# Transformer layer with forget-gated paged attention, convolution branch and routed experts

A Trainium2 kernel in Tile, and a series of changes to it. Each change is traced through the code, then its result is given.

The kernel runs attention, a convolution branch and a first normalisation, writes the rows `x1` to `x1d`, and then sends each token to experts out of `NE = 16`, with `CAP = 96` places per expert. For expert `e`, VectorE compares `slot` with `pos` to form one-hots, TensorE turns them into row indices and gates, and `gather` fetches the chosen rows into one of three `xgs` tiles. `x_t` transposes those rows, `up`, `glu` and `h_t` make the hidden activations in three blocks of 32 places, and `down` packs its products into the four 32-row groups of `py`. ScalarE copies `py` with the gates into `y`, and an accumulating scatter through `gix` adds `y` to `acc`; the last `KC = 2` experts are combined by one-hot matmuls instead. Tiles of one tag share slots, and each slot changes hands, and each reader waits, by the tracked accesses to the tiles.

## The inputs

The reference program's inputs, by name, type and shape:

~~~text
x_prompt: float32 [1, 512, 1024]
x_sample: float32 [8, 4, 1024]
cache_k: float32 [1, 20, 128, 8, 64]
cache_v: float32 [1, 20, 128, 8, 64]
cache_logf: float32 [1, 20, 128, 8]
state_conv: float32 [1, 8, 2, 512]
page_table: int32 [8, 2]
w_in: float32 [1, 1024, 5128]
b_f: float32 [1, 8]
conv_w: float32 [1, 3, 512]
w_conv_out: float32 [1, 512, 1024]
w_attn_out: float32 [1, 512, 1024]
w_o: float32 [1, 1024, 1024]
ln1_g: float32 [1, 1024]
ln1_b: float32 [1, 1024]
w_group: float32 [1, 1024, 4]
w_router: float32 [1, 1024, 16]
w1: float32 [1, 16, 1024, 512]
w3: float32 [1, 16, 1024, 512]
w2: float32 [1, 16, 512, 1024]
ln2_g: float32 [1, 1024]
ln2_b: float32 [1, 1024]
~~~

## The kernel

This version passes the check below. Parts that the changes do not touch are left out, as marked.

~~~python
from contextlib import ExitStack
import concourse.bass as bass
import concourse.tile as tile
from concourse import mybir
from concourse._compat import with_exitstack
from concourse.masks import make_identity
import concourse._compat as _compat
def _quiet(msg, *args, **kwargs):
    kwargs.pop("level", None)
_compat.warn_once_per_call_stack = _quiet
_compat.log.warn_once_per_call_stack = _quiet
F32 = mybir.dt.float32
F32R = mybir.dt.float32r
BF = mybir.dt.bfloat16
F16 = mybir.dt.float16
I32 = mybir.dt.int32
AF = mybir.ActivationFunctionType
ALU = mybir.AluOpType
AX = mybir.AxisListType.X
PSUM = bass.MemoryType.PSUM
D = 1024
NPR = 512
NSM = 32
T = NPR + NSM
HT = T // 2
NT = 5
NH = 8
HD = 64
PG = 128
NE = 16
NG = 4
EG = 4
NR = NG + NE
DE = 512
EPS = 1e-5
ALPHA = 2.0 ** 0.25
CAP = 96
BIG = 1.0e30
FAR = 1024.0
NRB = 2
NPRE = 6
UN0 = 2
SB = 3
NE0 = 2
TAIL = """add20 add01 mean0- add11 mean1- add21 mean2- square0- gain0- square1- factor0- offset0- square2- out0s copy30
gain1- factor1- copy31 mean3- square3- offset1- out1a gain2- factor2- copy40 offset2- copy41 out2s mean4- square4- gain3-
factor3- offset3- out3s gain4- factor4- offset_half40 offset_half41"""
WB = 4
KC = 2
ORDER = (4, 0, 1, 2, 3)
RING = ["pre"] * NPRE + ["rawb"] * NRB + ["raw"] * 2 + ["whl"] * 4 + ["half"] * 6
LAG = 2
MID = 4
FIRST = (1, 2, 3, 0, 4)
WARM = 8
DIRECT = (0, 2)
LNP = (1, 3)
ZJOB = 2
WK = (6, 4, 7, 5, 3, 16, 3)
XF = 3
VCUT = (0, 2, 5, 8)
RV = (0,)
QK0 = 5
QK1 = 4
XW = 3
CW = 3
X1Q = "gggaa"
ZPE = (3, 4)
AHEAD = 5
THR0 = 20
YB = 2
NXG = 3
VW = 260
HELD = (13, 14)
GATED = (17, 18, 19, 20, 21)
C_XC, C_BG, C_CG, C_Q, C_K, C_V, C_FG, C_GA, C_GB = 0, 512, 1024, 1536, 2048, 2560, 3072, 3080, 4104
@with_exitstack
def layer_kernel(ctx: ExitStack, tc: tile.TileContext, i_, o_):
# ... lines 79 to 108 left out
    def rows_of(t):
        return 128 if t < 4 else NSM
# ... lines 111 to 113 left out
    const = ctx.enter_context(tc.tile_pool(name="const", bufs=1))
    base_p = ctx.enter_context(tc.tile_pool(name="basep", bufs=1))
    psum = ctx.enter_context(tc.tile_pool(name="psum", bufs=1, space=PSUM))
    ph1 = ExitStack()
    p1 = ph1.enter_context(tc.tile_pool(name="p1", bufs=1))
    pha = ExitStack()
    pa = pha.enter_context(tc.tile_pool(name="pa", bufs=1, side="right"))
    def half(name, shape, dt=F32):
        return base_p.tile(shape, dt, name=name, tag="half", bufs=6)
    def halves_of(name, shape, dt=F32):
        return [half(f"{name}{a}", shape, dt) for a in range(2)]
    def ps_mm(name):
        return psum.tile([128, 2, 512], F32, name=name, tag="mm", bufs=2)
    def ps_s(name):
        return psum.tile([128, 512], F32, name=name, tag="s", bufs=2)
    def ps_t(name):
        return psum.tile([128, 4, 128], F32, name=name, tag="t", bufs=1)
    def ps_o(name):
        return psum.tile([128, 4, 128], F32, name=name, tag="o", bufs=1)
    def ps_4(name):
        return ps_s(name).rearrange("p (a b) -> p a b", a=4)
    def split(src, shape, name, eng=None, rnd=None):
        both = base_p.tile([128, 2] + shape[1:], F32R, name=name + "s", tag="whl", bufs=WB)
        h, l = both[:, 0], both[:, 1]
        if rnd:
            rnd.tensor_copy(h, src)
        else:
            nc.scalar.activation(h, src, AF.Copy)
        (eng or nc.vector).tensor_sub(l, src, h.bitcast(F32))
        return h, l
    def mm3(out, ah, al, bh, bl, first, last):
        mm(out, al, bh, start=first, stop=False)
        mm(out, ah, bl, start=False, stop=False)
        return mm(out, ah, bh, start=False, stop=last)
    onesb = const.tile([128, 128], BF, name="onesb")
    nc.vector.memset(onesb, 1.0)
    def keep_warm(out, n):
        for a in range(n):
            mm(out, onesb, onesb.unsqueeze(1).to_broadcast([128, 4, 128]), start=True, stop=True)
    keep_warm(ps_s("wake"), WARM)
    ident = const.tile([128, 128], F32, name="ident")
    make_identity(nc, ident)
    def f8(name, dt=F32, shape=None):
        return p1.tile(shape or [128, 4, T], dt, name=name, tag="f8", bufs=5)
    def raw_tile(name, w=256):
        return base_p.tile([128, 8, w], F32, name=name, tag="raw", bufs=2)
    def raw_in(c0, name, w=256):
        r = raw_tile(name, w)
        raw_ins.append(nc.sync.dma_start(r, w_in[:, :, c0:c0 + w]))
        return r
    raw_ins = []
    xa = [f8(f"xa{a}", shape=[128, 2, D]) for a in range(3)]
    def x_in(t):
        n = rows_of(t)
        nc.sync.dma_start(xa[t // 2][:n, t % 2], x_p[t * 128:(t + 1) * 128, :] if t < 4 else x_s)
# ... lines 169 to 177 left out
    bfb = pa.tile([128, NH], F32, name="bfb")
    nc.gpsimd.dma_start(bfb, i_["b_f"].to_broadcast([128, NH]))
    cw = p1.tile([128, 3, 4], F32, name="cw")
    nc.gpsimd.dma_start(cw, i_["conv_w"].rearrange("l j (f p) -> p (l j) f", p=128),
                        allow_slow_non_contiguous=True)
    st_sb = p1.tile([16, 512], F32, name="st_sb", tag="stsb")
    nc.gpsimd.dma_start(st_sb, st_rows)
    ptb = pa.tile([128, 16], I32, name="ptb")
    nc.gpsimd.dma_start(ptb, ptab.rearrange("n j -> (n j)").unsqueeze(0).to_broadcast([128, 16]))
    pt16 = pa.tile([16, 1], I32, name="pt16")
    for j in range(2):
        nc.gpsimd.dma_start(pt16[8 * j:8 * j + 8, :], ptab[:, j:j + 1])
    wrr = const.tile([128, 8, NR], F32, name="wrr")
    nc.gpsimd.dma_start(wrr[:, :, :NG], w_g)
    nc.gpsimd.dma_start(wrr[:, :, NG:], w_r)
    gb = const.tile([128, 2, 8], F32, name="gb")
# ... lines 194 to 211 left out
    smp = pa.tile([128, 8, NSM], F32, name="smp")
    sel = const.tile([128, NSM], F32, name="sel")
    halves = [(0, slice(0, HT)), (1, slice(HT, T))]
    def sample_rows(name, smp, w_of, n, part):
        pm = ps_mm(name)
        for i in range(2):
            for c in range(4):
                k = 2 * c + i
                mm(pm[32 * c:32 * c + 32, 0, :n], smp[:, k], w_of(k), start=i == 0, stop=i == 1,
                   skip_group_check=True)
        nc.scalar.activation(part[:, :n], pm[:, 0, :n], AF.Copy)
        mm(pm[:NSM, 1, :n], sel, part[:, :n], start=True, stop=True)
        return pm[:NSM, 1, :n]
    v = pa.tile([128, NT, 512], F32, name="v")
    zf = pa.tile([128, NT, NH], F32, name="zf")
# ... lines 227 to 229 left out
    for un in range(2):
# ... lines 231 to 239 left out
        def w_of(k):
            i = max(i for i in range(3) if cuts[i] <= k)
            return hl[i][0][:, k - cuts[i]], hl[i][1][:, k - cuts[i]]
        for t in (range(NT) if un == 0 else (4, 0, 1, 2, 3)):
            n = rows_of(t)
            if (un, t) == (0, 1):
                with tc.issue_after(xs[1][-1].ins):
                    nc.vector.tensor_reduce(sel, ident.rearrange("p (c j) -> p j c", c=4), axis=AX, op=ALU.add)
            if un == 0 and t + 1 < NT and t:
                xs.append(x_feat(t + 1))
# ... lines 250 to 259 left out
            else:
                part = pa.tile([128, VW], F32, name="vpart", tag="at_t", bufs=2)
                pv = sample_rows("pvs", smp, lambda k: rv[un][:, k], VW, part)
            if un == 0:
                nc.scalar.activation(v[:n, t, :VW], pv, AF.Copy)
            else:
                nc.scalar.activation(v[:n, t, VW:], pv[:, :512 - VW], AF.Copy)
                nc.vector.tensor_add(zf[:n, t], pv[:, 512 - VW:], bfb[:n])
    nc.gpsimd.dma_start(vp_o.rearrange("(t p) c -> p t c", p=128), v[:, :4])
    nc.gpsimd.dma_start(vs_o, v[:NSM, 4])
    zz = zf.rearrange("p t h -> p (t h)")
    lft = pa.tile([128, NT, NH], F32, name="lft")
    def fs(name):
        return pa.tile([128, NT * NH], F32, name=name)
    az, ez, u, lu = fs("az"), fs("ez"), fs("uz"), fs("lu")
    nc.scalar.activation(az, zz, AF.Abs)
    nc.scalar.activation(ez, az, AF.Exp, scale=-1.0)
    nc.vector.tensor_scalar(u, ez, 1.0, None, op0=ALU.add)
    ln_done = nc.scalar.activation(lu, u, AF.Ln)
    wtab = const.tile([128, 1], F32, name="wtab")
    with tc.issue_after(ln_done.ins):
        nc.scalar.activation(wtab, az[:, 0:1], AF.Exp, scale=0.0)
    nc.vector.tensor_scalar(lu, lu, 1e-30, None, op0=ALU.add)
    nc.vector.tensor_scalar(u, u, 1.0, 1e-30, op0=ALU.subtract, op1=ALU.add)
# ... lines 284 to 291 left out
    identb = const.tile([128, 128], BF, name="identb")
    nc.vector.tensor_copy(identb, ident)
    ones = pa.tile([128, 288], F32, name="ones")
    nc.gpsimd.memset(ones, 1.0)
    upto = pa.tile([128, 128], F32, name="upto")
    nc.gpsimd.affine_select(upto, ones[:, :128], pattern=[[1, 128]], compare_op=ALU.is_ge, fill=0.0,
                            base=0, channel_multiplier=-1)
    upto4 = pa.tile([NSM, NSM], F32, name="upto4")
    nc.gpsimd.affine_select(upto4.rearrange("p (n q) -> p n q", q=4),
                            upto[:NSM, :NSM].rearrange("p (n q) -> p n q", q=4), pattern=[[-4, 8], [0, 4]],
                            compare_op=ALU.is_ge, fill=0.0, base=0, channel_multiplier=1)
    cmask = pa.tile([128, 128], BF, name="cmask")
    nc.gpsimd.memset(cmask, 0.0)
    nc.gpsimd.affine_select(cmask, cmask, pattern=[[-1, 128]], compare_op=ALU.is_ge, fill=-BIG,
                            base=0, channel_multiplier=1)
    later = pa.tile([128, 128], F32, name="later")
    nc.gpsimd.affine_select(later, ones[:, :128], pattern=[[-1, 128]], compare_op=ALU.is_gt, fill=0.0,
                            base=0, channel_multiplier=1)
    before = const.tile([128, 128], BF, name="before")
    nc.gpsimd.affine_select(before, ones[:, :128], pattern=[[1, 128]], compare_op=ALU.is_gt, fill=0.0,
                            base=0, channel_multiplier=-1)
    rsel = pa.tile([NH, 4, NH, 4], F32, name="rsel")
    nc.gpsimd.affine_select(rsel, ones[:NH, :128].rearrange("p (a b c) -> p a b c", a=4, b=NH),
                            pattern=[[0, 4], [1, NH], [0, 4]], compare_op=ALU.is_equal, fill=0.0,
                            base=0, channel_multiplier=-1)
    prow = const.tile([128, 1], I32, name="prow")
    nc.gpsimd.iota(prow, pattern=[[0, 1]], base=0, channel_multiplier=1)
    pcol = const.tile([128, 1], F32, name="pcol")
    nc.vector.tensor_copy(pcol, prow)
    slot = const.tile([128, CAP], BF, name="slot")
    nc.gpsimd.iota(slot, pattern=[[1, CAP]], base=1, channel_multiplier=0,
                   allow_small_or_imprecise_dtypes=True)
    rn = pa.tile([128, 2], F32, name="rn")
    rni = pa.tile([128, 2], I32, name="rni")
    nc.vector.tensor_single_scalar(rni[:, 0:1], prow, 5, op=ALU.arith_shift_right)
    nc.vector.tensor_single_scalar(rni[:, 1:2], prow, 3, op=ALU.bitwise_and)
    nc.vector.tensor_copy(rn, rni)
    coln = p1.tile([128, 2, 8, 4], F32, name="coln", tag="trc", bufs=2)
    nc.gpsimd.iota(coln[:, 0], pattern=[[1, 8], [0, 4]], base=0, channel_multiplier=0,
                   allow_small_or_imprecise_dtypes=True)
    nc.gpsimd.iota(coln[:, 1], pattern=[[0, 8], [1, 4]], base=0, channel_multiplier=0,
                   allow_small_or_imprecise_dtypes=True)
    smask = pa.tile([128, 2, 32], BF, name="smask")
    for g in range(2):
        a = p1.tile([128, 32], F32, name="sma", tag="tra", bufs=2)
        b = p1.tile([128, 32], F32, name="smb", tag="trb", bufs=2)
# ... lines 338 to 343 left out
    pgi = pa.tile([128, 16], I32, name="pgi")
# ... lines 345 to 347 left out
    def page(rows, x, slot_):
        nc.gpsimd.indirect_dma_start(out=pages[slot_ // 4][:, slot_ % 4], out_offset=None, in_=rows,
                                     in_offset=bass.IndirectOffsetOnAxis(ap=pgi[:, x:x + 1], axis=0))
    for x in range(8):
        page(ck_rows, x, x)
    def proj_steps(wh, wl, box, name="pj"):
        pm = ps_mm(name)
        for hf, cs in halves:
            for k in range(8):
                mm3(pm[:, hf, :HT], wh[:, k], wl[:, k], xth[k // 4][:, k % 4, cs], xtl[k // 4][:, k % 4, cs], k == 0, k == 7)
                if k == 3:
                    yield
            if hf == 0:
                yield
        box.append(pm[:, :, :HT])
    def proj(wh, wl):
        box = []
        for _ in proj_steps(wh, wl, box):
            pass
        return box[0]
    def h2(ap):
        return ap.rearrange("p (a b) -> p a b", a=2)
    def cols(raw, c, name):
        return split(raw[:, :, c * 128:(c + 1) * 128], [128, 8, 128], name)
    qT, kT = f8("qT"), f8("kT")
    def qk_steps(un):
        raws = [raw_in(c0 + 256 * un, "wqk") for c0 in (C_Q, C_K)]
        for c in range(2):
            for dst, raw, sc in ((qT, raws[0], HD ** -0.5), (kT, raws[1], 1.0)):
                box = []
                yield from proj_steps(*cols(raw, c, "wqk"), box)
                nc.scalar.activation(h2(dst[:, 2 * un + c]), box[0], AF.Copy, scale=sc)
                yield
    stT = p1.tile([128, 4, 16], F32, name="stT")
    ych, ycl = f8("ych", F32R), f8("ycl", F32R)
    ctl = p1.tile([128, 4, 2 + 16], F32, name="ctl")
    def conv_steps():
        for un in range(2):
# ... lines 386 to 389 left out
            for c in range(2):
# ... lines 391 to 393 left out
                cg = p1.tile([128, T], F32, name="cg", tag="tra", bufs=2)
                nc.scalar.activation(h2(cg), box[0], AF.Copy)
                yield
                box = []
                yield from proj_steps(*cols(rx, c, "wxc"), box)
                pm = box[0]
                U = p1.tile([128, 2 + NPR + 48], F32, name="U", tag="trb", bufs=2)
# ... lines 401 to 407 left out
                V = p1.tile([128, T], F32, name="V", tag="trc", bufs=2)
# ... lines 409 to 421 left out
            for c in range(2):
# ... lines 423 to 425 left out
                V = vs[c]
# ... lines 427 to 430 left out
    def run(gen, n=10 ** 9):
        for _ in range(n):
            if next(gen, run) is run:
                return
# ... lines 435 to 443 left out
    cq = pa.tile([128, 4, NH], F32, name="cq")
    nc.vector.tensor_copy(cq.rearrange("p t h -> p (t h)"), cpv[:, :32])
    esb = pa.tile([NH, NSM], F32, name="esb")
# ... lines 447 to 450 left out
    nege = pa.tile([NH, NSM], F32, name="nege")
# ... lines 452 to 460 left out
    cc = p1.tile([NH, NPR], F32, name="cc", tag="stsb")
# ... lines 462 to 464 left out
    def later_steps():
        yield from qk_steps(1)
        yield from conv_steps()
    rest = later_steps()
    OT = f8("OT")
    ckbs = {}
    qks = {}
    def scores(pr, i):
        if i == 0:
            ckbs[pr] = pa.tile([128, 2, NPR], F32, name="ckb", tag="ckb", bufs=2)
            for hh in range(2):
                nc.gpsimd.dma_start(ckbs[pr][:, hh], cdr[2 * pr + hh:2 * pr + hh + 1, :].to_broadcast([128, NPR]))
        if i == 1:
            both = base_p.tile([128, 2, 2, NPR], F32R, name="qks", tag="whl", bufs=WB)
# ... lines 479 to 484 left out
        nm = pa.tile([128, 3, 2], F32, name="nm", tag="nm", bufs=4)
# ... lines 486 to 499 left out
        for hh in range(2):
            S = Ss[hh]
            h = 2 * pr + hh
            tt = pa.tile([128, 512], F32, name="at_t", tag="at_t", bufs=2)
# ... lines 504 to 506 left out
            pp = pa.tile([128, 512], F32, name="at_p", tag="at_p", bufs=4)
# ... lines 508 to 514 left out
    def weights_t(i, pp):
        ptp = ps_mm("ptp")
        for hh in range(2):
            for j in range(i + 1):
                nc.tensor.transpose(ptp[:, hh, j * 128:(j + 1) * 128], pp[hh][:, j * 128:(j + 1) * 128], ident)
        pt = pa.tile([128, 2, 512], F32, name="at_pt", tag="at_pt", bufs=2)
        n = 128 * (i + 1)
        nc.scalar.activation(pt[:, :, :n], ptp[:, :, :n], AF.Copy)
        return pt
    def values(pr, i, pt):
        po = (ps_t if i % 2 else ps_o)("po")[:, 0]
        for j in range(i + 1):
            for hh in range(2):
                h = 2 * pr + hh
                mm(po[64 * hh:64 * hh + 64], v[:, j, h * HD:(h + 1) * HD], pt[:, hh, j * 128:(j + 1) * 128],
                   start=j == 0, stop=j == i, skip_group_check=True)
        nc.scalar.activation(OT[:, pr, i * 128:(i + 1) * 128], po, AF.Copy)
    jobs = [(pr, i) for pr in range(4) for i in range(4)]
    pp = scores(*jobs[0])
    for x, (pr, i) in enumerate(jobs):
        if x == 13:
            lg = pa.tile([16, PG, NH], F32, name="lg", tag="ckb", bufs=2)
            nc.gpsimd.indirect_dma_start(out=lg.rearrange("p a b -> p (a b)"), out_offset=None, in_=cf_rows,
                                         in_offset=bass.IndirectOffsetOnAxis(ap=pt16[:, 0:1], axis=0))
        if x == ZJOB:
            zero = p1.tile([128, 512], F32, name="zero", tag="stsb")
# ... lines 541 to 556 left out
    lt = pa.tile([128, 16, NH], F32, name="lt", tag="lt")
# ... lines 558 to 564 left out
    dd = pa.tile([128, 2, 64], F32, name="dd", tag="dd")
    nc.vector.tensor_copy(dd, dps[:, 0].rearrange("p (a b) -> p a b", a=2))
    for g in range(2):
        tg = NPR + 16 * g
        qbd = pa.tile([128, 4, 4, 32], F32, name="qbd", tag="at_t", bufs=2)
# ... lines 570 to 576 left out
        eqr = pa.tile([NH, 4, NH, 4], F32, name="eqr", tag="eqr")
# ... lines 578 to 581 left out
        dde = pa.tile([128, 2, 32, 4], F32, name="dde", tag="dde")
# ... lines 583 to 585 left out
        S = ps_s("Ss")
# ... lines 587 to 594 left out
        for j in range(2):
            kts = []
            for n in range(4):
# ... lines 598 to 602 left out
                if n % 2 == 0:
                    kts.append(pa.tile([128, 2, 4, 128], F32, name="kt", tag="at_pt", bufs=2))
# ... lines 605 to 611 left out
        nm = pa.tile([128, 3], F32, name="nms", tag="nm", bufs=4)
        nc.vector.tensor_reduce(nm[:, 0:1], S[:, :288], axis=AX, op=ALU.max, negate=True)
        pp = pa.tile([128, 288], F32, name="sp", tag="at_t", bufs=2)
# ... lines 615 to 623 left out
        pt = pa.tile([128, 3, 128], F32, name="spt", tag="at_pt", bufs=2)
# ... lines 625 to 636 left out
        so = pa.tile([128, 512], F32, name="so", tag="at_p", bufs=4)
# ... lines 638 to 650 left out
    for t in range(NT):
# ... lines 652 to 655 left out
        ko = pa.tile([128, 4, 128], F32, name="ko", tag="at_p", bufs=4)
# ... lines 657 to 664 left out
    cpo = p1.tile([2, 512], F32, name="cpo", tag="tra", bufs=2)
# ... lines 666 to 670 left out
    cso = p1.tile([16, 512], F32, name="cso", tag="tra", bufs=2)
    nc.vector.tensor_copy(cso, cps[:16].rearrange("p a b -> p (a b)"))
    nc.gpsimd.dma_start(cs_o, cso)
    def raw_4k(src, name, tag="raw"):
        r = base_p.tile([128, 4, 512], F32, name=name, tag=tag, bufs=2)
        nc.sync.dma_start(r, src)
        return r
    pha.close()
    pr_p = ctx.enter_context(tc.tile_pool(name="prp", bufs=1, side="right"))
# ... lines 680 to 682 left out
    def piece_of(e, j):
        if j < 4:
            return [2, 2, 512], [(w[:, e, j], i) for i, w in enumerate((w1, w3))]
        return [2, D], [(w2[:, e, 2 * (j - 4):2 * (j - 4) + 2], None)]
    def raw_e(e, j):
        if ring["e"]:
            assert ring["e"][0][0] == (e, j)
            return ring["e"].pop(0)[1]
        return raw_load(e, j)
    def raw_load(e, j):
# ... lines 693 to 699 left out
        elif kind == "pre":
            r = pr_p.tile(shape, F32, name=name, tag="pre", bufs=NPRE)
        elif kind == "raw":
            r = base_p.tile(shape, F32, name=name, tag="raw", bufs=2)
        elif kind == "whl":
            r = base_p.tile(shape, F32, name=name, tag="whl", bufs=WB)
        else:
            r = p2.tile(shape, F32, name=name, tag="rawb", bufs=NRB)
# ... lines 708 to 715 left out
        if behind is not None:
            for ld in lds:
                tc.add_manual_dep(ld.ins, behind.ins.name,
# ... lines 719 to 723 left out
    def branch(w_out, c_gate, sh, sl, first):
# ... lines 725 to 737 left out
        for un in range(4):
# ... lines 739 to 745 left out
            for c in range(2):
# ... lines 747 to 749 left out
                e = p1.tile([128, T], F32, name="sg", tag=("tra", "trb", "trc")[f % 3], bufs=2)
# ... lines 751 to 773 left out
    p2 = ctx.enter_context(tc.tile_pool(name="p2", bufs=1))
    msm = p2.tile([128, 8, NSM], F32, name="msm", tag="soh", bufs=2)
# ... lines 776 to 779 left out
    for b in range(NXG):
        xgs.append(p2.tile([128, D], F32, name=f"xg{b}"))
# ... lines 782 to 787 left out
    def lnw(i, w):
        for a, nm_ in enumerate((f"ln{i}_g", f"ln{i}_b")):
            nc.sync.dma_start(w[a], i_[nm_].to_broadcast([128, D]))
        return w
    wr3 = p2.tile([128, 2, 8, 32], F32, name="wr3", tag="xgh", bufs=1)
# ... lines 793 to 797 left out
    def small(name, shape, dt=F32):
        return p2.tile([128] + shape, dt, name=name)
    def bc(ap, k):
        return ap.unsqueeze(len(ap.shape)).to_broadcast(list(ap.shape) + [k])
    order = ORDER
# ... lines 803 to 813 left out
    stt = p2.tile([128, NT, 2, 6], F32, name="stt")
    mvs = p2.tile([128, NT, 5], F32, name="mvs")
    def ln_stats(z, n, t, a):
        nc.vector.bn_stats(stt[:n, t, a], z[:n, a * 512:(a + 1) * 512])
    def ln_scale(n, t):
        m = mvs[:n, t]
        nc.vector.bn_aggr(m[:, 0:2], stt[:n, t])
        i = nc.vector.tensor_scalar(m[:, 2:3], m[:, 1:2], EPS, None, op0=ALU.add)
        nc.scalar.activation(m[:, 2:3], m[:, 2:3], AF.Sqrt)
        nc.vector.reciprocal(m[:, 3:4], m[:, 2:3])
        return m, i
    warm = p2.tile([128, 1], F32, name="warm")
    nc.vector.memset(warm, 1.0)
    def warm_sqrt():
        nc.scalar.activation(warm, warm, AF.Sqrt)
# ... lines 829 to 833 left out
    lpart = p2.tile([128, NT, 128], F32, name="lpart", tag="xgl", bufs=1)
# ... lines 835 to 840 left out
    def parts_of(x, n, cm=None):
# ... lines 842 to 849 left out
        zT = p2.tile([128, 4, 128], F32, name="zT", tag=("hh", "hl")[x % 2], bufs=1)
# ... lines 851 to 867 left out
        dv = p2.tile([128, 5, 4, 4], F32, name="dv", tag="dv", bufs=2)
# ... lines 869 to 881 left out
    def ln1_out(x):
# ... lines 883 to 885 left out
        x1 = p2.tile([128, D], F32, name="x1", tag="y", bufs=YB) if x < NT - 1 else rsm
        if x < NT - 1:
            nc.scalar.activation(x1[:m], res[t][:m], AF.Identity, bias=sc[:, 4:5], scale=sc[:, 3:4])
            nc.vector.tensor_mul(x1[:m], x1[:m], ln_g[:m])
            nc.gpsimd.tensor_add(x1[:m], x1[:m], ln_b[:m])
        else:
            def pre(a, prev):
                cs = slice(512 * a, 512 * a + 512)
                with tc.issue_after(prev.ins):
                    return nc.vector.scalar_tensor_tensor(x1[:m, cs], res[t][:m, cs], sc[:, 0:1], ln_g[:m, cs],
                                                          op0=ALU.subtract, op1=ALU.mult)
            def post(a, prev):
                cs = slice(512 * a, 512 * a + 512)
                with tc.issue_after(prev.ins):
                    return nc.vector.scalar_tensor_tensor(x1[:m, cs], x1[:m, cs], sc[:, 3:4], ln_b[:m, cs],
                                                          op0=ALU.mult, op1=ALU.add)
# ... lines 902 to 905 left out
        if x == NT - 1:
            for a in (0, 1):
                cs = slice(512 * a, 512 * a + 512)
                w = (nc.scalar, nc.sync)[a].dma_start(x1d[rows, cs], x1[:m, cs])
            return w
        w = q[X1Q[x]].dma_start(x1d[rows, :], x1[:m])
        if x in DIRECT:
            nc.gpsimd.dma_start(acc[rows, :], x1[:m])
        return w
    todo = []
    for n in range(2):
# ... lines 917 to 922 left out
        for x in (FIRST if n == 0 else range(NT)):
            t = order[x]
            if (n, x) == (0, 3):
                ones2 = p2.tile([128, 128], F32, name="ones2", tag="soh", bufs=2)
                nc.gpsimd.memset(ones2, 1.0)
                wsum = p2.tile([128, 2, 32], F32, name="wsum", tag="dv", bufs=2)
                nc.vector.tensor_reduce(wsum, wr3.rearrange("p a k j -> p a j k"), axis=AX, op=ALU.add)
                pcb = ps_s("pcb")
                mm(pcb[:, :64], ones2, wsum.rearrange("p a j -> p (a j)"), start=True, stop=True)
# ... lines 932 to 942 left out
            else:
                part = p2.tile([128, 512], F32, name="opart", tag="su", bufs=1)
                po = sample_rows("pos", msm, lambda k: raw_o[2 * n + k // 4][:, k % 4], 512, part)
            nc.vector.scalar_tensor_tensor(res[t][:m, cs], res[t][:m, cs], ALPHA, po, op0=ALU.mult, op1=ALU.add)
            ln_stats(res[t], m, t, n)
            if n == 1:
                sc, agg_last = ln_scale(m, t)
                cm = p2.tile([128, NR], F32, name="cm", tag="cm", bufs=2)
# ... lines 951 to 957 left out
                def both(x=x, cm=cm):
                    parts_of(x, 1, cm)
                    if x < NT - 1:
                        ln1_out(x)
# ... lines 962 to 967 left out
    keep_warm(wk[0], WK[3])
    pos = small("pos", [NT, NE], BF)
    nc.vector.scalar_tensor_tensor(pos.rearrange(flat), pps[:, :NT * NE], 1.0, asf.rearrange(flat),
                                   op0=ALU.add, op1=ALU.mult)
    E0 = NE - KC
    yhl, ohT = {}, {}
    gat = small("gat", [NE])
    gat2 = small("gat2", [NE, 2])
    gix = small("gix", [NE], I32)
    onehot = {}
    def onehots(e):
        oh = p2.tile([128, NT, CAP], BF, name="soh", tag="soh", bufs=2)
        nc.vector.tensor_tensor(oh, slot.unsqueeze(1).to_broadcast([128, NT, CAP]), bc(pos[:, :, e], CAP),
                                op=ALU.is_equal)
        onehot[e] = oh
        return oh
    def gate_of(e, parts):
        nc.vector.tensor_reduce(gat[:CAP, e:e + 1], parts, axis=AX, op=ALU.add)
        if e < E0:
            nc.scalar.activation(gat2[64:, e, 0:1], gat[:64, e:e + 1], AF.Copy)
            for q in range(4):
                nc.scalar.activation(gat2[32 * q:32 * q + 32, e, 1:2], gat[64:96, e:e + 1], AF.Copy)
    def to_index(e, me):
        return nc.vector.tensor_scalar(gix[:CAP, e:e + 1], me, FAR, None, op0=ALU.add)
    def place(e):
        pmt = ps_s("pmt")
        oh = onehots(e)
        for x in range(NT):
            mm(pmt[:CAP, :5], oh[:, x], mv[:, x, e], start=x == 0, stop=x == NT - 1)
        me = p2.tile([CAP, 1], F32, name="me", tag="me", bufs=2)
        nc.vector.tensor_reduce(me, pmt[:CAP, 0:2], axis=AX, op=ALU.add)
        to_index(e, me)
        gate_of(e, pmt[:CAP, 2:5])
    def gather(e):
        return nc.gpsimd.indirect_dma_start(out=xgs[e % NXG][:CAP], out_offset=None, in_=x1d,
                                     in_offset=bass.IndirectOffsetOnAxis(ap=gix[:CAP, e:e + 1], axis=0),
                                     bounds_check=T - 1, oob_is_err=False)
    def place_early(e):
        oh = onehots(e)
        pm0 = ps_s("pm0")
        for x in range(NT):
            mm(pm0[:CAP, :1], oh[:, x], tokh[:, x:x + 1], start=x == 0, stop=x == NT - 1)
        return to_index(e, pm0[:CAP, :1]), gather(e)
    def gates_early(e):
        oh = onehot[e]
        pg0 = ps_s("pg0")
        for x in range(NT):
            mm(pg0[:CAP, :3], oh[:, x], mv[:, x, e, 2:5], start=x == 0, stop=x == NT - 1)
        gate_of(e, pg0[:CAP, :3])
    gix0, first = place_early(0)
    second = place_early(1)[1]
    keep_warm(wk[0], WK[4])
    gl = lgt[:, :, :NG]
    el = lgt[:, :, NG:]
    oh1 = small("oh1", [NT, NE])
    oh2 = small("oh2", [NT, NE])
    nc.vector.scalar_tensor_tensor(oh1, rank[:, :, NG:], 0.0, asf, op0=ALU.is_equal, op1=ALU.mult)
    nc.vector.tensor_sub(oh2, asf, oh1)
    pick = p2.tile([128, NT, NE], F32, name="pick", tag="dv", bufs=2)
    m1, m2, gm = small("m1", [NT]), small("m2", [NT]), small("gm", [NT])
    nc.vector.tensor_mul(pick, oh1, el)
    nc.vector.tensor_reduce(m1, pick, axis=AX, op=ALU.add)
    nc.vector.tensor_mul(pick, oh2, el)
    nc.vector.tensor_reduce(m2, pick, axis=AX, op=ALU.add)
    ge = small("ge", [NT, 4])
    nc.vector.tensor_mul(ge, goh, gl)
    nc.vector.tensor_reduce(gm, ge, axis=AX, op=ALU.add)
    nc.vector.tensor_sub(ge, gl, bc(gm, 4))
    nc.scalar.activation(ge, ge, AF.Exp)
    pg = small("pg", [NT])
    nc.vector.tensor_reduce(pg, ge, axis=AX, op=ALU.add)
    nc.vector.reciprocal(pg, pg)
    nc.vector.tensor_scalar(pg, pg, 1.0 / ALPHA, None, op0=ALU.mult)
    w2e = small("w2e", [NT])
    nc.vector.tensor_sub(w2e, m2, m1)
    nc.scalar.activation(w2e, w2e, AF.Exp)
    nc.scalar.activation(wtab, w2e[:, 0:1], AF.Silu, scale=0.0)
    wa = small("wa", [NT])
    nc.vector.tensor_scalar(wa, w2e, 1.0, None, op0=ALU.add)
    nc.vector.reciprocal(wa, wa)
    nc.vector.tensor_mul(wa, wa, pg)
    wb = small("wb", [NT])
    nc.vector.tensor_mul(wb, wa, w2e)
    gt = small("gt", [NT, NE])
    gr = p2.tile([128, NT, NE], F32, name="gr", tag="dv", bufs=2)
    nc.vector.tensor_mul(gt, oh1, bc(wa, NE))
    nc.vector.tensor_mul(gr, oh2, bc(wb, NE))
    nc.vector.tensor_add(gt, gt, gr)
    mv = small("mv5", [NT, NE, 5], BF)
    nc.vector.tensor_copy(mv[:, :, :, 0:2], tokc.unsqueeze(2).to_broadcast([128, NT, NE, 2]))
    nc.vector.tensor_copy(mv[:, :, :, 2], gt)
    nc.vector.tensor_sub(gr, gt, mv[:, :, :, 2])
    nc.vector.tensor_copy(mv[:, :, :, 3], gr)
    nc.vector.tensor_sub(gr, gr, mv[:, :, :, 3])
    nc.vector.tensor_copy(mv[:, :, :, 4], gr)
    over = small("over", [NT, NE])
    nc.vector.tensor_scalar(over, pos, float(CAP + 1), None, op0=ALU.is_ge)
    nc.vector.tensor_mul(over, over, gt)
    pmax = small("pmax", [1])
    nc.vector.tensor_reduce(pmax, pos.rearrange(flat), axis=AX, op=ALU.max)
    pmT = ps_s("pmT")
    nc.tensor.transpose(pmT[:1, :128], pmax, ident)
    keep_warm(wk[0], WK[5])
    flag = small("flag", [1])
    nc.vector.tensor_reduce(flag[:1], pmT[:1, :128], axis=AX, op=ALU.max)
    flagi = small("flagi", [1], I32)
    nc.vector.tensor_copy(flagi[:1], flag[:1])
    def rows_by_two(xr):
        return xr.rearrange("c (j p r) -> c j r p", p=128, r=2)
    def x_t(e):
        x = p2.tile([128, 8, CAP], F32, name="xgT", tag=("xgh", "xgl")[e % 2], bufs=1)
        if e:
            rows = rows_by_two(xgs[e % NXG])
            for g in range(3):
                for j in range(4):
# ... lines 1083 to 1085 left out
        for q in range(2):
            pp = (ps_t if q == 0 else ps_o)("xgT")
            for k in range(4):
                nc.tensor.transpose(pp[:, k, :CAP], rows_by_two(xgs[e % NXG])[:CAP, 2 * q + k // 2, k % 2],
                                    ident[:CAP, :CAP])
            sl = slice(4 * q, 4 * q + 4)
            if q:
                nc.vector.tensor_copy(x[:, sl], pp[:, :, :CAP])
            else:
                nc.scalar.activation(x[:, sl], pp[:, :, :CAP], AF.Copy)
        return x
    def up_round(g, pab, x, raws, ks):
        out = pab.rearrange("p a b -> p (a b)")[:, 256 * g:256 * g + 256].rearrange("p (a b f) -> p a b f", a=2, f=32)
        for k in ks:
            rhs = raws[k // 2][:, :, k % 2].rearrange("p a (b c f) -> p a b c f", c=4, f=32)
            for c in range(4):
                mm(out[32 * c:32 * c + 32], x[:, k, 32 * g:32 * g + 32], rhs[:, :, :, c], start=k == 0 and g != 1,
                   stop=k == 7, skip_group_check=True)
    def up(e, a, pab, x):
        for j in (2 * a, 2 * a + 1):
            raws = {j: raw_e(e, j)}
            for k in (2 * j, 2 * j + 1):
                for g in range(3):
                    up_round(g, pab, x, raws, (k,))
    def glu(pab):
        ab = pab.rearrange("p a b -> p (a b)")[:, :768].rearrange("p (s a c) -> p s a c", s=3, a=2)
        su = p2.tile([128, 3, 128], F32, name="su", tag="su", bufs=1)
        nc.scalar.activation(su, ab[:, :, 0], AF.Silu)
        nc.vector.tensor_mul(su, su, ab[:, :, 1])
        return su
    def h_t(su, tag="hh"):
        h = p2.tile([128, 4, CAP], F32, name="hT", tag=tag, bufs=1)
        h_done.append(nc.vector.transpose(h.rearrange("p b (g s) -> p g b s", g=3),
                                          su.rearrange("p g (b f) -> p g b f", b=4)))
        return h
    h_done = []
    pe_last = []
    def down_round(r, py, h, raws, ks):
        for k in ks:
            for q in range(4):
                g, c = (q % 2, 2 * (q // 2) + r) if r < 2 else (2, q)
                mm(py[32 * q:32 * q + 32, 256 * r:256 * r + 256], h[:, k, 32 * g:32 * g + 32],
                   raws[k // 2][:, k % 2, 256 * c:256 * c + 256], start=k == 0 and r != 1, stop=k == 3,
                   skip_group_check=True)
    def down(e, h):
        y = p2.tile([CAP, D], F32, name="y", tag="y", bufs=YB)
        py = ps_mm("py").rearrange("p a b -> p (a b)")
        for j in range(2):
            raws = {j: raw_e(e, 4 + j)}
            for k in (2 * j, 2 * j + 1):
                for r in range(3):
                    down_round(r, py, h, raws, (k,))
        nc.scalar.activation(y[:64, :512], py[:64, :512], AF.Copy, scale=gat[:64, e:e + 1])
        nc.scalar.activation(y[:64, 512:], py[64:, :512], AF.Copy, scale=gat2[64:, e, 0:1])
        for q in range(4):
            nc.scalar.activation(y[64:, 256 * q:256 * q + 256], py[32 * q:32 * q + 32, 512:768], AF.Copy,
                                 scale=gat2[32 * q:32 * q + 32, e, 1:2])
        nc.gpsimd.indirect_dma_start(out=acc, out_offset=bass.IndirectOffsetOnAxis(ap=gix[:CAP, e:e + 1], axis=0),
                                     in_=y, in_offset=None, bounds_check=T - 1, oob_is_err=False,
                                     compute_op=ALU.add)
    def down_raws(e):
        return [raw_e(e, 4 + j) for j in range(2)]
    def down_mm(py, raws, n, h, ks=range(4)):
        for k in ks:
            pe_last.append(mm(py[:CAP], h[:, k], raws[k // 2][:, k % 2, n * 512:(n + 1) * 512], start=k == 0,
                              stop=k == 3))
    def onehots_t(e):
        if not ohT:
            ohT["all"] = pr_p.tile([CAP, KC, NT, 128], F32R, name="ohT", tag="pre", bufs=NPRE)
        ohp = psum.tile([CAP, NT, 128], BF, name="ohp", tag="o", bufs=1)
        for x in range(NT):
            nc.tensor.transpose(ohp[:, x], onehot[e][:, x], identb)
        ohT[e] = ohT["all"][:, e - E0]
        nc.vector.tensor_copy(ohT[e], ohp)
    def keep_half(e, n, py):
        cs = slice(n * 512, (n + 1) * 512)
        yh, yl = yhl[e][:, 0, cs], yhl[e][:, 1, cs]
        return (nc.scalar.activation(yh, py, AF.Copy, scale=gat[:CAP, e:e + 1]),
                nc.vector.scalar_tensor_tensor(yl, py, gat[:CAP, e:e + 1], yh.bitcast(F32), op0=ALU.mult,
                                               op1=ALU.subtract))
    def down_kept(e, h):
        yhl[e] = p2.tile([CAP, 2, D], F32R, name="yhl", tag="rawb", bufs=NRB)
        raws = down_raws(e)
        for n in range(2):
            py = ps_s("py")
            down_mm(py, raws, n, h)
            keep_half(e, n, py[:CAP])
    nxt = x_t(0)
    keep_warm(wk[0], WK[6])
    su = None
    for e in range(NE):
        pab = ps_mm("pab")
        cur = nxt
        if e == NE - 1:
            ht = h_t(su)
        up(e, 0, pab, cur)
        if e == 0:
            for a in range(2):
                gates_early(a)
            for a in range(2, NXG + 1):
                place(a)
                gather(a)
        if su is not None and e < NE - 1:
            ht = h_t(su)
        if e + 1 < NE:
            nxt = x_t(e + 1)
# ... lines 1192 to 1195 left out
        up(e, 1, pab, cur)
        if e + 1 + NXG < NE:
            place(e + 1 + NXG)
            gather(e + 1 + NXG)
        if e == NE - 1:
            su = glu(pab)
            ht2 = h_t(su, "hl")
            with tc.issue_after(h_done[-1].ins):
                onehots_t(e)
        if su is not None and e < NE - 1:
            (down if e - 1 < E0 else down_kept)(e - 1, ht)
        if e < NE - 1:
            su = glu(pab)
        if e == NE // 2:
            top = nc.values_load(flagi[:1, 0:1], min_val=0, max_val=T)
    zt = []
    def z_load(x):
        t = order[x]
        if x % 2 == 0:
            zt.append(pr_p.tile([128, 2, D], F32, name="z", tag="pre", bufs=NPRE))
        m = rows_of(t)
        z = zt[-1][:m, x % 2]
        if x in DIRECT:
            return
        nc.sync.dma_start(z, x1d[t * 128:t * 128 + m, :])
    def z_add(x):
        t = order[x]
        m = rows_of(t)
        z = zt[x // 2][:m, x % 2]
        if x in DIRECT:
            nc.sync.dma_start(z, acc[t * 128:t * 128 + m, :])
        else:
            nc.gpsimd.dma_start(z, acc[t * 128:t * 128 + m, :], accum_op=ALU.add)
    def z_part(x, e, ns=(0, 1)):
        m = rows_of(order[x])
        for n in ns:
            cs = slice(n * 512, (n + 1) * 512)
            mm(pz[x][n][:m], ohT[e][:, x, :m], yhl[e][:, 1, cs], start=e == E0, stop=False)
            pe_last.append(mm(pz[x][n][:m], ohT[e][:, x, :m], yhl[e][:, 0, cs], start=False,
                              stop=e == NE - 1 and x not in ZPE))
# ... lines 1236 to 1250 left out
    lw = pr_p.tile([128, 2, D], F32, name="lnw", tag="pre", bufs=NPRE)
# ... lines 1252 to 1258 left out
    junk = p2.tile([128, D], F32, name="junk", tag="y", bufs=YB)
    ws = [p2.tile([128, 8], F32, name=f"ws{t}") for t in range(NT)]
    eps2 = p2.tile([128, 1], F32, name="eps2")
    nc.gpsimd.memset(eps2, EPS / ALPHA ** 2)
    eps3 = p2.tile([128, 1], F32, name="eps3")
    nc.gpsimd.memset(eps3, -0.5 * EPS / ALPHA ** 2)
    class Rows:
        def __init__(self, t, z, keep=lambda i: i):
            m = rows_of(t)
            self.t, self.m, self.z, self.keep = t, m, z[:m], keep
            self.s, self.nm, self.q, self.r, self.v, self.f, self.s2 = (ws[t][:m, a:a + 1] for a in range(7))
        def half(self, n):
            return self.z[:, n * 512:(n + 1) * 512]
        def add(self, n, pz):
            self.keep(nc.vector.scalar_tensor_tensor(self.half(n), self.half(n), 1.0, pz[n][:self.m], op0=ALU.mult,
                                                     op1=ALU.add, accum_out=(self.s, self.s2)[n]))
        def copy(self, n, pz):
            self.keep(nc.scalar.activation(self.half(n), pz[n][:self.m], AF.Copy, accum_out=(self.s, self.s2)[n]))
        def mean(self):
            self.keep(nc.vector.tensor_scalar(self.nm, self.s, self.s2, -1.0 / D, op0=ALU.add, op1=ALU.mult))
        def square(self):
            self.keep(nc.scalar.activation(junk[:self.m], self.z, AF.Square, bias=self.nm, accum_out=self.q))
            self.keep(nc.scalar.activation(self.r, self.q, AF.Sqrt, bias=eps2[:self.m], scale=1.0 / D))
            self.keep(nc.scalar.activation(self.v, self.q, AF.Identity, bias=eps3[:self.m], scale=-0.5 / D))
        def factor(self):
            k = self.keep
            k(nc.vector.reciprocal(self.r, self.r))
            k(nc.vector.scalar_tensor_tensor(self.f, self.v, self.r, self.r, op0=ALU.mult, op1=ALU.mult))
            k(nc.vector.scalar_tensor_tensor(self.f, self.f, 1.5, self.r, op0=ALU.add, op1=ALU.mult))
        def gain(self):
            self.keep(nc.vector.scalar_tensor_tensor(self.z, self.z, self.nm, ln_g[:self.m], op0=ALU.add,
                                                     op1=ALU.mult))
        def offset(self):
            self.keep(nc.vector.scalar_tensor_tensor(self.z, self.z, self.f, ln_b[:self.m], op0=ALU.mult,
                                                     op1=ALU.add))
        def offset_half(self, n):
            self.keep(nc.vector.scalar_tensor_tensor(self.half(n), self.half(n), self.f,
                                                     ln_b[:self.m, n * 512:(n + 1) * 512], op0=ALU.mult, op1=ALU.add))
            dst = (y_p[self.t * 128:(self.t + 1) * 128] if self.t < 4 else y_s)[:, n * 512:(n + 1) * 512]
            self.keep((nc.sync, nc.scalar)[n].dma_start(dst, self.half(n)))
        def out(self, eng=nc.sync):
            self.keep(eng.dma_start(y_p[self.t * 128:(self.t + 1) * 128, :] if self.t < 4 else y_s, self.z))
    rows = [Rows(t, zt[x // 2][:, x % 2], tc.keep_in_program_order) for x, t in enumerate(order)]
    e = NE - 1
    yhl[e] = p2.tile([CAP, 2, D], F32R, name="yhl", tag="rawb", bufs=NRB)
# ... lines 1304 to 1340 left out
    with tc.If(top > CAP):
        for e in range(E0, NE):
            yo = p2.tile([CAP, D], F32, name="yo", tag="xgl", bufs=1)
# ... lines 1344 to 1358 left out
        with tc.For_i(0, NE, 1) as e:
            gov = p2.tile([128, NT], F32, name="gov")
# ... lines 1361 to 1368 left out
            for n in range(2):
                wt = base_p.tile([128, 1, 4, 512], F32, name="wt2", tag="raw", bufs=2)
                nc.sync.dma_start(wt, w2[:, bass.ds(e, 1), :, n * 512:(n + 1) * 512])
                wdn.append(wt)
            for t in range(NT):
                m = rows_of(t)
                xt = p2.tile([128, D], F32, name="xt", tag="xgl", bufs=1)
                nc.sync.dma_start(xt[:m], x1d[t * 128:t * 128 + m, :])
                xT = p2.tile([128, 8, 128], F32, name="xoT", tag="xgh", bufs=1)
# ... lines 1378 to 1387 left out
                su = p2.tile([128, 512], F32, name="suo", tag="su", bufs=1)
# ... lines 1389 to 1393 left out
                hT = p2.tile([128, 4, 128], F32, name="hoT", tag="hh", bufs=1)
# ... lines 1395 to 1412 left out
_INS = ['x_prompt', 'x_sample', 'cache_k', 'cache_v', 'cache_logf', 'state_conv', 'page_table',
        'w_in', 'b_f', 'conv_w', 'w_conv_out', 'w_attn_out', 'w_o', 'ln1_g', 'ln1_b',
        'w_group', 'w_router', 'w1', 'w3', 'w2', 'ln2_g', 'ln2_b']
_OUTS = [((1, 512, 1024), 'float32'), ((8, 4, 1024), 'float32'),
# ... lines 1417 to 1419 left out
def kernel(**inputs):
# ... lines 1421 to 1427 left out
    for name in _INS:
        a = _np.ascontiguousarray(inputs[name])
        arrays[f"in_{name}_dram"] = a
        ins[name] = nc.dram_tensor(f"in_{name}_dram", a.shape, _mybir.dt.from_np(a.dtype), kind="ExternalInput").ap()
    for i, (shape, dtype) in enumerate(_OUTS):
        dt = _mybir.dt.from_np(_np.dtype(dtype))
        outs.append(nc.dram_tensor(f"out_{i}_dram", shape, dt, kind="ExternalOutput").ap())
# ... lines 1435 to 1439 left out
~~~

## The check

Each version is built for the chip and then run in the instruction-level simulator with its race detector on. The run must end, and the outputs must be finite and agree with the reference within bounds. A version can fail by a data race (a PSUM bank conflict among them), a semaphore race, a deadlock, NaN or inf, wrong values, a read of memory that it has not written, or a refusal by the build. The simulator fills memory that was never written with NaN and refuses most reads of bytes that still belong to an earlier tile. Tile gives a tile its slot at its first write; tiles of one tag take their slots in the order in which the code first writes them, while other ready work may be reordered; a deadlock over slots is found when the kernel is built.

## Change 1, to the kernel above

~~~diff
--- before.py
+++ after.py
@@ -999,8 +999,8 @@
         to_index(e, me)
         gate_of(e, pmt[:CAP, 2:5])
     def gather(e):
-        return nc.gpsimd.indirect_dma_start(out=xgs[e % NXG][:CAP], out_offset=None, in_=x1d,
-                                     in_offset=bass.IndirectOffsetOnAxis(ap=gix[:CAP, e:e + 1], axis=0),
+        return nc.gpsimd.indirect_dma_start(out=xgs[e % NXG], out_offset=None, in_=x1d,
+                                     in_offset=bass.IndirectOffsetOnAxis(ap=gix[:, e:e + 1], axis=0),
                                      bounds_check=T - 1, oob_is_err=False)
     def place_early(e):
         oh = onehots(e)
~~~

The change widens `gather` so that its destination is all 128 rows of `xgs[e % NXG]` and its offsets are all 128 rows of `gix[:, e:e + 1]`, instead of the first `CAP`. Two things are to be checked: whether every row of `gix` that `gather` reads has been written before, and whether the readers of `xgs` use only rows that hold gathered data.

`gix` is `small("gix", [NE], I32)`, a tile of 128 rows and 16 columns. The code from its creation to `place_early(0)` is printed without a gap, and there it is written by `to_index` alone, into `gix[:CAP, e:e + 1]`. `CAP = 96`, so that is rows 0 to 95. `place_early(0)` evaluates `to_index(e, pm0[:CAP, :1])` first and `gather(e)` second. The first call stores 96 words of column 0; the second now takes 128 offsets from the same column.

Offsets 96 to 127 lie in 32 rows that this tile has not written. Their bytes are whatever that memory held before, and the gather uses them as row numbers. The read is illegal with the first expert.

On the side of `xgs`, the printed transposes in `x_t` take `[:CAP, ...]`, and `x` has only `CAP` columns. Rows 96 to 127 of `xgs` therefore feed nothing, so this place holds. The fault is the read of the leftover offsets itself.

Verdict: it reads memory that it has not written, or goes out of bounds.

Result: the version read memory that it had not written, or went out of bounds.

~~~text
RuntimeError: Attempt to read data for sbuf tensor gix_4844 (id: 382) accessed memory that's potentially conflicting with
  - ych_558 (line 157, id: 67)
~~~

## Change 2, to the kernel above

~~~diff
--- before.py
+++ after.py
@@ -318,9 +318,11 @@
     nc.gpsimd.iota(prow, pattern=[[0, 1]], base=0, channel_multiplier=1)
     pcol = const.tile([128, 1], F32, name="pcol")
     nc.vector.tensor_copy(pcol, prow)
-    slot = const.tile([128, CAP], BF, name="slot")
-    nc.gpsimd.iota(slot, pattern=[[1, CAP]], base=1, channel_multiplier=0,
-                   allow_small_or_imprecise_dtypes=True)
+    slot = const.tile([128, 128], BF, name="slot")
+    for b, first_slot in enumerate((1, 65, 33)):
+        nc.gpsimd.iota(slot[:, 32 * b:32 * b + 32], pattern=[[1, 32]], base=first_slot, channel_multiplier=0,
+                       allow_small_or_imprecise_dtypes=True)
+    nc.gpsimd.memset(slot[:, 96:], -1.0)
     rn = pa.tile([128, 2], F32, name="rn")
     rni = pa.tile([128, 2], I32, name="rni")
     nc.vector.tensor_single_scalar(rni[:, 0:1], prow, 5, op=ALU.arith_shift_right)
@@ -976,26 +978,27 @@
     gix = small("gix", [NE], I32)
     onehot = {}
     def onehots(e):
-        oh = p2.tile([128, NT, CAP], BF, name="soh", tag="soh", bufs=2)
-        nc.vector.tensor_tensor(oh, slot.unsqueeze(1).to_broadcast([128, NT, CAP]), bc(pos[:, :, e], CAP),
+        oh = p2.tile([128, NT, 128], BF, name="soh", tag="soh", bufs=2)
+        nc.vector.tensor_tensor(oh, slot.unsqueeze(1).to_broadcast([128, NT, 128]), bc(pos[:, :, e], 128),
                                 op=ALU.is_equal)
         onehot[e] = oh
         return oh
     def gate_of(e, parts):
         nc.vector.tensor_reduce(gat[:CAP, e:e + 1], parts, axis=AX, op=ALU.add)
         if e < E0:
-            nc.scalar.activation(gat2[64:, e, 0:1], gat[:64, e:e + 1], AF.Copy)
+            for b in (0, 64):
+                nc.scalar.activation(gat2[b + 32:b + 64, e, 0:1], gat[b:b + 32, e:e + 1], AF.Copy)
             for q in range(4):
-                nc.scalar.activation(gat2[32 * q:32 * q + 32, e, 1:2], gat[64:96, e:e + 1], AF.Copy)
+                nc.scalar.activation(gat2[32 * q:32 * q + 32, e, 1:2], gat[32:64, e:e + 1], AF.Copy)
     def to_index(e, me):
-        return nc.vector.tensor_scalar(gix[:CAP, e:e + 1], me, FAR, None, op0=ALU.add)
+        return nc.vector.tensor_scalar(gix[:, e:e + 1], me, FAR, None, op0=ALU.add)
     def place(e):
         pmt = ps_s("pmt")
         oh = onehots(e)
         for x in range(NT):
-            mm(pmt[:CAP, :5], oh[:, x], mv[:, x, e], start=x == 0, stop=x == NT - 1)
-        me = p2.tile([CAP, 1], F32, name="me", tag="me", bufs=2)
-        nc.vector.tensor_reduce(me, pmt[:CAP, 0:2], axis=AX, op=ALU.add)
+            mm(pmt[:, :5], oh[:, x], mv[:, x, e], start=x == 0, stop=x == NT - 1)
+        me = p2.tile([128, 1], F32, name="me", tag="me", bufs=2)
+        nc.vector.tensor_reduce(me, pmt[:, 0:2], axis=AX, op=ALU.add)
         to_index(e, me)
         gate_of(e, pmt[:CAP, 2:5])
     def gather(e):
@@ -1006,21 +1009,21 @@
         oh = onehots(e)
         pm0 = ps_s("pm0")
         for x in range(NT):
-            mm(pm0[:CAP, :1], oh[:, x], tokh[:, x:x + 1], start=x == 0, stop=x == NT - 1)
-        return to_index(e, pm0[:CAP, :1]), gather(e)
+            mm(pm0[:, :1], oh[:, x], tokh[:, x:x + 1], start=x == 0, stop=x == NT - 1)
+        return to_index(e, pm0[:, :1]), gather(e)
     def gates_early(e):
         oh = onehot[e]
         pg0 = ps_s("pg0")
         for x in range(NT):
-            mm(pg0[:CAP, :3], oh[:, x], mv[:, x, e, 2:5], start=x == 0, stop=x == NT - 1)
+            mm(pg0[:CAP, :3], oh[:, x, :CAP], mv[:, x, e, 2:5], start=x == 0, stop=x == NT - 1)
         gate_of(e, pg0[:CAP, :3])
     gix0, first = place_early(0)
     second = place_early(1)[1]
     keep_warm(wk[0], WK[4])
     gl = lgt[:, :, :NG]
     el = lgt[:, :, NG:]
-    oh1 = small("oh1", [NT, NE])
-    oh2 = small("oh2", [NT, NE])
+    picks = p2.tile([128, 2, NT, NE], F32, name="picks", tag="su", bufs=1)
+    oh1, oh2 = picks[:, 0], picks[:, 1]
     nc.vector.scalar_tensor_tensor(oh1, rank[:, :, NG:], 0.0, asf, op0=ALU.is_equal, op1=ALU.mult)
     nc.vector.tensor_sub(oh2, asf, oh1)
     pick = p2.tile([128, NT, NE], F32, name="pick", tag="dv", bufs=2)
@@ -1123,24 +1126,28 @@
     def down_round(r, py, h, raws, ks):
         for k in ks:
             for q in range(4):
-                g, c = (q % 2, 2 * (q // 2) + r) if r < 2 else (2, q)
+                g, c = (q // 2 * 2, 2 * (q % 2) + r) if r < 2 else (1, q)
                 mm(py[32 * q:32 * q + 32, 256 * r:256 * r + 256], h[:, k, 32 * g:32 * g + 32],
                    raws[k // 2][:, k % 2, 256 * c:256 * c + 256], start=k == 0 and r != 1, stop=k == 3,
                    skip_group_check=True)
+    ys = [p2.tile([128, D], F32, name="y", tag="y", bufs=YB) for _ in range(YB)]
+    for y in ys:
+        nc.gpsimd.memset(y[96:], 0.0)
     def down(e, h):
-        y = p2.tile([CAP, D], F32, name="y", tag="y", bufs=YB)
+        y = ys[e % YB]
         py = ps_mm("py").rearrange("p a b -> p (a b)")
         for j in range(2):
             raws = {j: raw_e(e, 4 + j)}
             for k in (2 * j, 2 * j + 1):
                 for r in range(3):
                     down_round(r, py, h, raws, (k,))
-        nc.scalar.activation(y[:64, :512], py[:64, :512], AF.Copy, scale=gat[:64, e:e + 1])
-        nc.scalar.activation(y[:64, 512:], py[64:, :512], AF.Copy, scale=gat2[64:, e, 0:1])
+        for b in (0, 64):
+            nc.scalar.activation(y[b:b + 32, :512], py[b:b + 32, :512], AF.Copy, scale=gat[b:b + 32, e:e + 1])
+            nc.scalar.activation(y[b:b + 32, 512:], py[b + 32:b + 64, :512], AF.Copy, scale=gat2[b + 32:b + 64, e, 0:1])
         for q in range(4):
-            nc.scalar.activation(y[64:, 256 * q:256 * q + 256], py[32 * q:32 * q + 32, 512:768], AF.Copy,
+            nc.scalar.activation(y[32:64, 256 * q:256 * q + 256], py[32 * q:32 * q + 32, 512:768], AF.Copy,
                                  scale=gat2[32 * q:32 * q + 32, e, 1:2])
-        nc.gpsimd.indirect_dma_start(out=acc, out_offset=bass.IndirectOffsetOnAxis(ap=gix[:CAP, e:e + 1], axis=0),
+        nc.gpsimd.indirect_dma_start(out=acc, out_offset=bass.IndirectOffsetOnAxis(ap=gix[:, e:e + 1], axis=0),
                                      in_=y, in_offset=None, bounds_check=T - 1, oob_is_err=False,
                                      compute_op=ALU.add)
     def down_raws(e):
@@ -1154,7 +1161,7 @@
             ohT["all"] = pr_p.tile([CAP, KC, NT, 128], F32R, name="ohT", tag="pre", bufs=NPRE)
         ohp = psum.tile([CAP, NT, 128], BF, name="ohp", tag="o", bufs=1)
         for x in range(NT):
-            nc.tensor.transpose(ohp[:, x], onehot[e][:, x], identb)
+            nc.tensor.transpose(ohp[:, x], onehot[e][:, x, :CAP], identb)
         ohT[e] = ohT["all"][:, e - E0]
         nc.vector.tensor_copy(ohT[e], ohp)
     def keep_half(e, n, py):
~~~

The change permutes the slots in blocks of 32, pads `slot` to 128 columns and the scatter to 128 rows, keeps `y` in two lasting tiles and puts `oh1` and `oh2` under tag `su`. Two things are to be checked: whether `slot`, `gat2`, `down_round` and the copies into `y` agree on each block's rows, and whether rows 96 to 127 of `gix` and `y` are written and add nothing to `acc`.

Column j of `oh` becomes row j of `gix` and `gat`, so any one-to-one numbering of the 96 places serves; `slot` puts 1–32, 65–96 and 33–64 into blocks 0, 1 and 2. `h[:, k, 32 * g:32 * g + 32]` is block g. For r < 2, q = 0 to 3 gives g = 0, 0, 2, 2 and c = r, 2 + r, r, 2 + r. Rows 0–31 and 64–95 of `py[:, :512]` are thus the left halves of blocks 0 and 2, the rows 32 above them the right halves. The copies with b = 0 and 64 take these, scaled by `gat[b:b + 32]` or its copy in `gat2[b + 32:b + 64, e, 0:1]`. For r = 2, block 1 goes to `y[32:64]` with `gat[32:64]`.

Columns 96–127 of `slot` are -1, while `pos` counts from 1, with 0 for an untaken token. Their sums are 0, `to_index` writes 1024, and the scatter skips it, since `T - 1` is 543. `y[96:]` is zeroed in both `ys`.

`opart`, the earlier tile of tag `su`, is read inside `sample_rows` before `picks` is written, and `picks` is last read for `gr`, before `glu` writes `su`.

Verdict: it passes the check.

Result: the version passed the check.

## Change 3, to the kernel above

~~~diff
--- before.py
+++ after.py
@@ -1012,15 +1012,15 @@
         oh = onehot[e]
         pg0 = ps_s("pg0")
         for x in range(NT):
-            mm(pg0[:CAP, :3], oh[:, x], mv[:, x, e, 2:5], start=x == 0, stop=x == NT - 1)
+            mm(pg0[:CAP, :3], oh[:, x, :CAP], mv[:, x, e, 2:5], start=x == 0, stop=x == NT - 1)
         gate_of(e, pg0[:CAP, :3])
     gix0, first = place_early(0)
     second = place_early(1)[1]
     keep_warm(wk[0], WK[4])
     gl = lgt[:, :, :NG]
     el = lgt[:, :, NG:]
-    oh1 = small("oh1", [NT, NE])
-    oh2 = small("oh2", [NT, NE])
+    picks = p2.tile([128, 2, NT, NE], F32, name="picks", tag="su", bufs=1)
+    oh1, oh2 = picks[:, 0], picks[:, 1]
     nc.vector.scalar_tensor_tensor(oh1, rank[:, :, NG:], 0.0, asf, op0=ALU.is_equal, op1=ALU.mult)
     nc.vector.tensor_sub(oh2, asf, oh1)
     pick = p2.tile([128, NT, NE], F32, name="pick", tag="dv", bufs=2)
~~~

The change slices the one-hot operand in `gates_early` to `:CAP` and makes `oh1` and `oh2` two halves of one tile, `picks`, under tag `su` with one buffer. Two things are to be checked: whether `oh[:, x, :CAP]` names the columns that `pg0[:CAP, :3]` needs, and whether all uses of `picks` fall between the last read of `opart` and the first write of `su` in `glu`.

`onehots` makes `oh` as `[128, NT, CAP]`, so `oh[:, x, :CAP]` is its full 96 columns, one for each row of `pg0[:CAP, :3]`. Tag `soh` has two buffers; `place_early(0)` and `place_early(1)` fill them, and `gates_early` reads both before `place(2)` makes the next. The operand holds the right one-hots.

Tag `su` has one slot. Its largest printed tiles are `opart` and `suo` with 512 × 4 = 2048 bytes per partition; `picks` needs 2 × 5 × 16 × 4 = 640 and `su` 1536, so the slot does not grow. `opart` is written and read inside `sample_rows`, in the loop over `n`, which needs nothing from `picks`. After that loop `oh1` is the first write of `picks`, and `oh2` fills the other, disjoint half. The two products for `pick`, then `gt` from `oh1` and `gr` from `oh2`, read them.

The last two reads also need `wa` and `wb`, which come from `lgt`, `goh` and the picks, not from `su`. `glu` first writes `su` later, in the expert loop, after `up(e, 1, pab, cur)`. The slot passes `opart`, `picks`, `su` without a circle.

Verdict: it passes the check.

Result: the version passed the check.
